# A change to a kernel

A Trainium2 kernel in raw Bass. Each change is traced through the code before it is run; then its result is given, and at the end why.

## The inputs

From the reference program:

~~~python
D_MODEL = 1024
BATCH = 1
SEQ = 128
DEPTH = 2
DEC_BATCH = 1
DEC_SEQ = 128
PAST_LEN = 128
GRID_W = 64
A_HEADS = 8
A_KV_HEADS = 2
A_HEAD_DIM = 64
A_WINDOW = 128
A_BLOCK = 128
ROPE_BASE = 10000.0
B_HEADS = 4
B_HEAD_DIM = 64
B_DECAY_RANK = 64
B_AAA_RANK = 64
B_GATE_RANK = 128
B_GN_EPS = 64e-5
C_HEADS = 4
C_KEY_DIM = 32
C_VAL_DIM = 64
C_GATE_RANK = 16
C_GATE_NORM = 16.0
C_CHUNK = 64
D_FF = 2816
N_EXPERTS = 8
TOP_K = 2
D_FF_EXPERT = 3584
LN_EPS = 1e-5
DN_ALPHA = (2.0 * DEPTH) ** 0.25
DN_BETA = (8.0 * DEPTH) ** -0.25
A_Q_W = A_HEADS * A_HEAD_DIM
A_KV_W = A_KV_HEADS * A_HEAD_DIM
B_W = B_HEADS * B_HEAD_DIM
C_K_W = C_HEADS * C_KEY_DIM
C_V_W = C_HEADS * C_VAL_DIM
IN_SPLITS = (A_Q_W, A_KV_W, A_KV_W, B_W, B_W, B_W, C_K_W, C_K_W, C_V_W, C_V_W, D_MODEL, D_MODEL, D_MODEL)
IN_W = sum(IN_SPLITS)
NEG_INF = -1e30
F32 = jnp.float32
kernel_name = "hybrid_prefix_swa_rwkv7_gla_diffusion_step"
~~~

The reference program's inputs, by name, type and shape:

~~~text
x_prompt: float32 [1, 128, 1024]
x_sample: float32 [1, 128, 1024]
cache_attn_k: float32 [1, 2, 128, 2, 64]
cache_attn_v: float32 [1, 2, 128, 2, 64]
state_rwkv: float32 [1, 2, 2, 4, 64, 64]
state_gla: float32 [1, 2, 2, 4, 32, 64]
c: float32 [1, 1024]
c_ctx: float32 [1024]
w_ada: float32 [2, 1024, 6144]
b_ada: float32 [2, 6144]
w_in: float32 [2, 1024, 5376]
attn_sink: float32 [2, 8]
rwkv_w0: float32 [2, 2, 256]
rwkv_w_a: float32 [2, 2, 1024, 64]
rwkv_w_b: float32 [2, 2, 64, 256]
rwkv_a0: float32 [2, 2, 256]
rwkv_a_a: float32 [2, 2, 1024, 64]
rwkv_a_b: float32 [2, 2, 64, 256]
rwkv_g_a: float32 [2, 1024, 128]
rwkv_g_b: float32 [2, 128, 256]
rwkv_k_k: float32 [2, 256]
rwkv_k_a: float32 [2, 256]
rwkv_r_k: float32 [2, 4, 64]
rwkv_ln_g: float32 [2, 256]
rwkv_ln_b: float32 [2, 256]
gla_gate_a: float32 [2, 2, 1024, 16]
gla_gate_b: float32 [2, 2, 16, 128]
gla_gate_bias: float32 [2, 2, 128]
gla_norm_g: float32 [2, 64]
w_up_a: float32 [2, 512, 1024]
w_up_b: float32 [2, 256, 1024]
w_up_c: float32 [2, 256, 1024]
w_out: float32 [2, 1024, 1024]
ln1_g: float32 [2, 1024]
ln1_b: float32 [2, 1024]
ln2_g: float32 [2, 1024]
ln2_b: float32 [2, 1024]
ffn_w_gate: float32 [1, 1024, 2816]
ffn_w_up: float32 [1, 1024, 2816]
ffn_w_down: float32 [1, 2816, 1024]
moe_router: float32 [1, 1024, 8]
moe_w_gate: float32 [1, 8, 1024, 3584]
moe_w_up: float32 [1, 8, 1024, 3584]
moe_w_down: float32 [1, 8, 3584, 1024]
~~~

## The kernel

This version passes the check below. Parts that the changes do not touch are left out, as marked.

~~~python
from contextlib import ExitStack
import numpy as np
import concourse.bass as bass
from concourse import mybir
ALU = mybir.AluOpType
ACT = mybir.ActivationFunctionType
# ... lines 7 to 12 stand in the diff
TOK = 2 * P
L = 2
TW = 256
RING = 6
FF = 2816
FFE = 3584
# ... lines 19 to 25 stand in the diff
LEVELS = 6
SMALL = ["decay_rate", "gate_gla"]
FIRST = SMALL + ["q0", "q1", "kv", "br", "bk", "bv", "cqk", "cv", "cog"]
GATES = [f"gate{i}" for i in range(12)]
PROJ = FIRST + GATES
ADA_TILES = 6 * D // TW
# ... lines 32 to 39 left out
def build_constants():
# ... lines 41 to 43 left out
    def add(name, a):
        CST[name] = (sum(x.shape[1] for x in parts), a.shape[1])
        parts.append(a.astype(np.float32))
# ... lines 47 to 53 left out
    first, second = row < 64, row >= 64
# ... lines 55 to 68 left out
    ang = (pos[dim // 32][:, :] * inv[dim % 16][:, None]).astype(np.float32)
    add("cos", np.cos(ang))
    add("sin", np.sin(ang))
    same = row // 32 == col // 32
# ... lines 73 to 78 stand in the diff
def build_program(nc, ins, outs):
    ctx = ExitStack()
    with ctx:
        def sb(name, shape, dt=F32):
            return ctx.enter_context(nc.sbuf_tensor(name, shape, dt))
        used_names = {}
        def sem(name):
            if name not in used_names:
                used_names[name] = ctx.enter_context(nc.semaphore(name))
            return used_names[name]
# ... lines 89 to 91 left out
        hT = sb("hT", [P, KC, TOK])
# ... lines 93 to 110 left out
        router = sb("router", [P, KC, NE])
# ... lines 112 to 125 left out
        oaT = sb("oaT", [P, 4, TOK])
        obT = sb("obT", [P, 2, TOK])
        ocT = sb("ocT", [P, 2, TOK])
        WORK, WIDE = 8832, 9600
# ... lines 130 to 138 stand in the diff
        def ada_rows(t, n):
            return t[32 * (n % 2):32 * (n % 2) + 2, 0:TW]
        def C(name):
            a, n = CST[name]
            return cst[:, a:a + n]
# ... lines 144 to 149 left out
        def carver(area, size, start=0):
            at = [start]
            def cut(*shape):
                a, n = at[0], int(np.prod(shape))
                assert a + n <= size, (a, n, size)
                at[0] = a + n
                return shaped(area[:, a:a + n], shape)
            return cut
        def bk(i, *shape):
            return shaped(bank[i][:, 0:int(np.prod(shape))], shape)
        cut = carver(work, WORK)
# ... lines 161 to 164 left out
        cut = carver(work, WORK)
# ... lines 166 to 169 left out
        cut = carver(wide, WIDE)
# ... lines 171 to 178 left out
        cut = carver(wide, WIDE, shared)
# ... lines 180 to 182 left out
        cut = carver(work, WORK)
        glog, gtm = cut(512), cut(512)
        EG, EGn, Qh = cut(4, P), cut(4, P), cut(P)
        Qx, KcG, attT = cut(4, 4, P), cut(4, P), cut(4, 4, P)
        K2g, K2gn, s0gc, ecg = cut(2, P), cut(2, P), cut(2, 64), cut(2)
        oc, gsq = cut(512), cut(512)
        sg = carver(wide, WIDE)(24, TOK)
        cut = carver(work, WORK)
# ... lines 191 to 200 stand in the diff
            if name == "decay_rate":
                return [((slice(None), 64 * d + 128 * a, 64), ins[w][l, d].rearrange("(c p) n -> p c n", p=P))
                        for a, w in enumerate(["rwkv_w_a", "rwkv_a_a"]) for d in range(2)]
            if name == "gate_gla":
                return [((slice(None), 0, P), ins["rwkv_g_a"][l].rearrange("(c p) n -> p c n", p=P))] + [
                    ((slice(None), P + 16 * d, 16), ins["gla_gate_a"][l, d].rearrange("(c p) n -> p c n", p=P))
# ... lines 207 to 213 left out
        def slot8(s):
            return ring[:, s, :].rearrange("p (c n) -> p c n", c=KC)
        def slot2(s):
            return ring[:, s, :].rearrange("p (c n) -> p c n", c=2)
# ... lines 218 to 223 left out
        def tile_number(l, name):
            return MIX_BASE[l] + MIX[l].index(name) + 1
# ... lines 226 to 233 left out
        def evacuated(eng, l, name):
            who, k = evac_at[name]
            eng.wait_ge(sem(f"ev_{who}"), (EV_ACT if who == "act" else EV_DVE) * l + k)
        def dense_loop(eng, unit):
            for par in range(2):
                unit(0, par, par, par, True)
            with eng.Fori(1, DENSE_UNITS // 2) as i:
# ... lines 241 to 256 stand in the diff
                              ("w0row", w0row), ("glbrow", glbrow), ("sinkB", sinkB), ("router", router)]:
                sp.dma_start(dst[:], ins[name]).then_inc(sem("params_in"), 16)
            def layer_params(l):
                if l > 0:
                    sp.wait_ge(sem("gla_out"), l)
                for name, dst in [("wbB", wbB), ("abB", abB), ("gbw", gbw), ("glb", glb), ("s0r", s0r),
                                  ("s0g", s0g), ("kcT", kcT), ("vc", vc)]:
                    sp.dma_start(dst[:], ins[name][:, l]).then_inc(sem("layer_in"), 16)
            layer_params(0)
            ada = ins["w_ada"].rearrange("l (c p) n -> p l c n", p=P)
            for n in range(ADA_FIRST):
                if n >= RING:
                    sp.wait_ge(sem("ada_used"), n + 1 - RING)
                sp.dma_start(slot8(n % RING), ada[:, 0, :, n * TW:(n + 1) * TW]).then_inc(sem(f"ada_full{n % RING}"), 16)
            def mixer_tiles(l):
                for i, name in enumerate(MIX[l]):
                    s = i % RING
                    if i >= RING:
                        sp.wait_ge(sem("tile_used"), MIX_BASE[l] + i - RING + 1)
                    elif l == 0:
                        sp.wait_ge(sem("ada_used"), ADA_FIRST - RING + s + 1)
                    else:
                        sp.wait_ge(sem("dense_gu_used" if s % 3 < 2 else "dense_d_used"),
# ... lines 280 to 285 left out
                    elif name in PROJ:
                        for (_, c0, cn), src in w_tile(l, name):
                            sp.dma_start(slot8(s)[:, :, c0:c0 + cn], src).then_inc(full, 16)
                    elif name.startswith("up_a"):
                        j0 = 2 * int(name[-1])
                        wa = ins["w_up_a"][l].rearrange("(g j d) n -> g d j n", g=2, j=4)
                        for g in range(2):
                            sp.dma_start(slot2(s)[64 * g:64 * g + 64], wa[g, :, j0:j0 + 2, :]).then_inc(full, 16)
                    else:
                        if name in ("up_b", "up_c"):
                            w = ins["w_" + name][l]
                        else:
                            w = ins["w_out"][l][int(name[-1]) * 256:int(name[-1]) * 256 + 256, :]
                        sp.dma_start(slot2(s), w.rearrange("(c p) n -> p c n", p=P)).then_inc(full, 16)
            def unit_loads(kind, u, par, gate, up, down):
                for k, src in enumerate([gate, up, down]):
                    s = 3 * par + k
                    if u is None:
                        l = int(kind == "moe")
# ... lines 305 to 311 stand in the diff
            du = ins["ffn_w_up"][0].rearrange("(c p) n -> p c n", p=P)
            dd = ins["ffn_w_down"][0].rearrange("(u c p) n -> p u c n", p=P, c=2)
            def dense_unit(e, r, u, par, first=False):
                cols = bass.ds(u * TW, TW)
                unit_loads("dense", None if first else u, par, dg[:, :, cols], du[:, :, cols],
                           dd[:, bass.ds(u, 1)].rearrange("p u c n -> p (u c) n"))
            dense_loop(sp, dense_unit)
            layer_params(1)
            mixer_tiles(1)
            mg = ins["moe_w_gate"][0].rearrange("e (c p) n -> p e c n", p=P)
            mu = ins["moe_w_up"][0].rearrange("e (c p) n -> p e c n", p=P)
            md = ins["moe_w_down"][0].rearrange("e (u c p) n -> p (e u) c n", p=P, c=2)
            def moe_unit(e, r, u, par, first=False):
                cols = bass.ds(r * TW, TW)
# ... lines 326 to 333 stand in the diff
        @block.gpsimd
        def _(pool):
            for l in range(L):
# ... lines 337 to 351 left out
        def _(pe):
            mm = nc.tensor.matmul
            ident = C("ident")
            def acc(out, pairs, **kw):
                for n, (a, b) in enumerate(pairs):
                    last = mm(out, a, b, start=(n == 0), stop=(n == len(pairs) - 1), **kw)
                return last
            pe.wait_ge(sem("silu_c"), 1)
            def ada_tile(n, s, full, used):
# ... lines 361 to 363 left out
                acc(ada_rows(bank[0], n), [(cS[:, c, :], slot8(s)[:, c, :])
                                           for c in range(KC)]).then_inc(used, 1)
# ... lines 366 to 378 left out
            def early_tiles(count):
                for _ in range(count):
# ... lines 381 to 386 left out
                    ada_tile(n, s, (sem(f"mix_full{s}"), full), sem("tile_used"))
# ... lines 388 to 391 left out
            def project(l, names):
                if names is FIRST:
                    pe.wait_ge(sem("h_ready"), 2 * l + 1)
                for name in names:
# ... lines 396 to 420 left out
                    last.then_inc(sem("tile_used"), 1)
            def attention(l):
# ... lines 423 to 425 left out
                mm(bank[3][:, 0:P], C("rot"), kT[:, P:TOK], start=True, stop=True).then_inc(sem("rot_done"), 1)
# ... lines 427 to 567 left out
            def rwkv_norm(l):
                mm(bank[2][:, :], C("blkm"), yT[:, :, :], start=True, stop=True).then_inc(sem("gn_mean"), 1)
                pe.wait_ge(sem("gn_sq"), l + 1)
                mm(bank[3][:, :], C("blkm"), rtmp, start=True, stop=True).then_inc(sem("gn_var"), 1)
            def gla(l):
# ... lines 573 to 609 left out
                mm(bank[5][:, :], C("blkm"), gsq, start=True, stop=True).then_inc(sem("gms_done"), 1)
            def rows_outer(l, tiles, src, first_bank):
                n = 0
                for name in tiles:
# ... lines 614 to 621 left out
                    last.then_inc(sem("tile_used"), 1)
# ... lines 623 to 632 left out
            def layer_norm(n):
                pe.wait_ge(sem("ln_y"), n + 1)
                acc(bank[0][:, 0:TOK], [(C("mean_d"), yLN[:, m, :]) for m in range(KC)]).then_inc(sem("ln_mean"), 1)
                pe.wait_ge(sem("ln_sq"), n + 1)
                acc(bank[1][:, 0:TOK], [(C("mean_d"), mtmp[:, m, :]) for m in range(KC)]).then_inc(sem("ln_var"), 1)
            def gate_up(kind, par, k):
                pe.wait_ge(sem(f"{kind}_full{3 * par}"), k * 16)
                for h in range(2):
                    acc(bk(2 * par, 2, TOK)[:, h, :], [(slot8(3 * par)[:, c, P * h:P * h + P], hT[:, c, :])
                                                       for c in range(KC)])
                pe.wait_ge(sem(f"{kind}_full{3 * par + 1}"), k * 16)
                for h in range(2):
                    last = acc(bk(2 * par + 1, 2, TOK)[:, h, :], [(slot8(3 * par + 1)[:, c, P * h:P * h + P], hT[:, c, :])
                                                                  for c in range(KC)])
                last.then_inc(sem(f"{kind}_gu_used"), 1)
            def down(kind, par, k, hid_count):
                pe.wait_ge(sem(f"{kind}_full{3 * par + 2}"), k * 16)
                pe.wait_ge(sem(f"{kind}_hid"), hid_count)
                for c in range(2):
                    for m in range(KC):
# ... lines 653 to 673 stand in the diff
                gate_up(kind, 0, 1)
                def turn(i):
                    for par in (1, 0):
                        if par == 0 or not isinstance(i, int):
                            pe.wait_ge(sem(f"{kind}_hid"), i * 2 + (0 if par else 1))
# ... lines 679 to 693 stand in the diff
                rwkv_inputs(l)
                for st in range(2):
                    rwkv_stream(l, st)
                rwkv_norm(l)
                gla(l)
# ... lines 699 to 705 stand in the diff
            af = nc.scalar.activation
            steps = [0]
            def chained(ins):
                steps[0] += 1
                ins.then_inc(sem("act_chain"), 1)
                act.wait_ge(sem("act_chain"), steps[0])
            act.wait_ge(sem("params_in"), 10 * 16)
            af(cS[:], cT[:], ACT.Sigmoid).then_inc(sem("sig_c"), 1)
            def ada_row(n):
                act.wait_ge(sem("ada_used") if n < ADA_FIRST else sem("tile_used"),
# ... lines 716 to 722 left out
            def square_root(buf):
                roots[0] += 1
                act.wait_ge(sem("root_in"), roots[0])
                af(buf, buf, ACT.Sqrt).then_inc(sem("root_out"), 1)
            def project(l, names):
                for name in names:
                    if EVAC[name] != "act" and name != "cog":
                        continue
                    act.wait_ge(sem("tile_used"), tile_number(l, name))
                    b = bk(PROJ.index(name) % 2, 2, TOK)
                    done = sem("ev_act")
                    if name == "decay_rate":
                        af(tanhT[:], b[:, 0, :], ACT.Tanh)
                        af(aaT[:], b[:, 1, :], ACT.Copy).then_inc(done, 1)
                    elif name == "gate_gla":
                        af(sgaT[:], b[:, 0, :], ACT.Sigmoid)
                        af(glaT[:], b[0:32, 1, :], ACT.Copy).then_inc(done, 1)
                    elif name == "cog":
                        af(ogs[:], b, ACT.Sigmoid).then_inc(sem("sig_og"), 1)
                    elif name in GATES:
                        i = GATES.index(name)
                        af(sg[:, 2 * i:2 * i + 2, :], b, ACT.Sigmoid).then_inc(done, 1)
                    else:
                        dst = {"br": rT, "bv": vT, "cv": cv}[name]
                        af(dst[:], b, ACT.Copy).then_inc(done, 1)
            def attention(l):
# ... lines 749 to 755 left out
                af(esink, esink, ACT.Exp).then_inc(sem("probs_exp"), 1)
# ... lines 757 to 760 left out
            def rwkv(l):
# ... lines 762 to 768 left out
                af(gT, bk(6, 2, TOK), ACT.Copy).then_inc(sem("rw_act"), 1)
                square_root(rtmp2)
                for st in range(2):
                    k = 2 * l + st + 1
                    act.wait_ge(sem("cum_done"), k)
                    if st == 1:
                        af(ecr, bank[4][:, 0:4], ACT.Exp).then_inc(sem("center_ready"), 1)
                    for d in range(2):
                        b = bk(2 + d, 2, 2, P)
                        af(Ep[d], b, ACT.Exp)
                        af(En[d], b[:, :, 0, :], ACT.Exp, scale=-1.0).then_inc(sem("decays_ready"), 1)
# ... lines 780 to 783 left out
                    for d in range(2):
                        act.wait_ge(sem("x_done"), 2 * (k - 1) + d + 1)
                        af(Xs[d], bank[2 + d][:, 0:256], ACT.Copy).then_inc(sem("xs_ready"), 1)
                    for d in range(2):
                        act.wait_ge(sem("u_done"), 2 * (k - 1) + d + 1)
                        af(nU[d], bank[4 + d][:, 0:256], ACT.Copy, scale=-1.0).then_inc(sem("nu_ready"), 1)
                    act.wait_ge(sem("y_done"), k)
                    af(yT[:, :, P * st:P * st + P], bk(6, 2, P), ACT.Copy).then_inc(sem("yT_ready"), 1)
                square_root(rtmp2)
            def gla(l):
                act.wait_ge(sem("gabs_ready"), l + 1)
                chained(af(glog, glog, ACT.Exp))
                af(glog, glog, ACT.Ln, bias=1.0).then_inc(sem("gln_ready"), 1)
                act.wait_ge(sem("gcum_done"), l + 1)
                af(ecg, bank[4][:, 0:2], ACT.Exp)
                af(EG, bk(3, 4, P), ACT.Exp)
                af(EGn, bk(3, 4, P), ACT.Exp, scale=-1.0).then_inc(sem("gdecay_ready"), 1)
            def unit_sigmoid(kind):
                def unit(e, r, u, par, first=False):
                    act.wait_ge(sem(f"{kind}_gu_used"), u + 1)
                    if not first:
# ... lines 805 to 810 stand in the diff
                rwkv(l)
                gla(l)
                square_root(gtm)
                project(l, GATES)
                square_root(rstd)
# ... lines 816 to 824 stand in the diff
            v = nc.vector
            steps = [0]
            def chained(ins):
                steps[0] += 1
                ins.then_inc(sem("dve_chain"), 1)
                dve.wait_ge(sem("dve_chain"), steps[0])
            mul = lambda o, a, b: v.tensor_tensor(o, a, b, ALU.mult)
            add = lambda o, a, b: v.tensor_tensor(o, a, b, ALU.add)
            sub = lambda o, a, b: v.tensor_tensor(o, a, b, ALU.subtract)
            def scaled(o, a, s1, s2=None):
                return v.tensor_scalar(o, a, s1, s2, ALU.mult, ALU.add) if s2 is not None else \
                    v.tensor_scalar(o, a, s1, None, ALU.mult)
# ... lines 837 to 842 left out
            def inverse_root(buf, source, eps):
                roots[0] += 1
                v.tensor_scalar(buf, source, eps, None, ALU.add).then_inc(sem("root_in"), 1)
# ... lines 846 to 852 left out
            mul(cS[:], cS[:], cT[:]).then_inc(sem("silu_c"), 1)
# ... lines 854 to 862 left out
            def modulate(l, sub_layer):
# ... lines 864 to 867 left out
                last.then_inc(sem("h_ready"), 1)
            def project(l):
                for name in FIRST:
                    if EVAC[name] != "dve":
                        continue
                    dve.wait_ge(sem("tile_used"), tile_number(l, name))
# ... lines 874 to 893 left out
            def attention(l):
# ... lines 895 to 921 left out
                scaled(mneg, mneg, -1.0).then_inc(sem("max_ready"), 1)
# ... lines 923 to 926 left out
                mul(pL, pL, over(den[:, 8:16], 256, 2)).then_inc(sem("probs_ready"), 1)
# ... lines 928 to 934 left out
            def rwkv_inputs(l):
                evacuated(dve, l, "bv")
                par = lambda i: rv[:, l, i:i + 1]
# ... lines 938 to 962 left out
            def rwkv_stream(l, st):
                k = 2 * l + st + 1
                cols = slice(P * st, P * st + P)
# ... lines 966 to 970 left out
                for d in range(2):
# ... lines 972 to 980 left out
                    mul(KcR[d], ktT[:, d, :, cols], En[d]).then_inc(sem("khat_ready"), 1)
                for d in range(2):
# ... lines 983 to 993 left out
                    add(TmT[d], TmT[d], over(C("ident"), 4)).then_inc(sem("mats_read"), 1)
                for j in range(1, LEVELS + 1):
                    n = (k - 1) * LEVELS + j
                    for d in range(2):
                        dve.wait_ge(sem(f"inv_MT{d}"), n)
                        mul(P1[d], bk(2 + 3 * d, 4, P), over(C(f"lv{j}"), 4)).then_inc(sem(f"inv_P{d}"), 1)
                    for d in range(2):
# ... lines 1001 to 1003 left out
                        sub(TmT[d], TmT[d], bk(4 + 3 * d, 4, P)).then_inc(sem(f"inv_T{d}"), 1)
# ... lines 1005 to 1017 left out
            def rwkv_norm(l):
                dve.wait_ge(sem("gn_mean"), l + 1)
                chained(sub(yT, yT, bk(2, 2, TOK)))
                mul(rtmp, yT, yT).then_inc(sem("gn_sq"), 1)
# ... lines 1022 to 1028 left out
                mul(obT[:], yT, gT).then_inc(sem("rwkv_out"), 1)
            def gla(l):
# ... lines 1031 to 1033 left out
                sub(glog, gtm, glog).then_inc(sem("gabs_ready"), 1)
                dve.wait_ge(sem("gln_ready"), l + 1)
                sub(glog, gtm, glog).then_inc(sem("glog_ready"), 1)
                dve.wait_ge(sem("gdecay_ready"), l + 1)
                for st in range(2):
                    for d in range(2):
                        x = 2 * st + d
                        cols = slice(P * st, P * st + P)
# ... lines 1042 to 1058 left out
                mul(gsq, oc, oc).then_inc(sem("gsq_ready"), 1)
# ... lines 1060 to 1068 left out
            def merge(l):
                evacuated(dve, l, "gate11")
                for br, tile in enumerate(["up_a1", "up_b", "up_c"]):
                    dve.wait_ge(sem("tile_used"), tile_number(l, tile))
                    if br > 0:
                        dve.wait_ge(sem("up_read"), 3 * l + br)
                    for b in range(4):
                        ps = bk((4 if br == 1 else 0) + b, 2, TOK)
                        gate = sg[:, 8 * br + 2 * b:8 * br + 2 * b + 2, :]
                        last = mul((merged if br == 0 else mtmp)[:, 2 * b:2 * b + 2, :], ps, gate)
                    if br > 0:
                        chained(last)
# ... lines 1081 to 1093 stand in the diff
                dve.wait_ge(sem("ln_mean"), n + 1)
                chained(sub(yLN, yLN, over(bank[0][:, 0:TOK], KC)))
                mul(mtmp, yLN, yLN).then_inc(sem("ln_sq"), 1)
                dve.wait_ge(sem("ln_var"), n + 1)
                inverse_root(rstd, bank[1][:, 0:TOK], LN_EPS)
                chained(mul(yLN, yLN, over(rstd, KC)))
                for m in range(KC):
                    last = scaled(xT[:, m, :], yLN[:, m, :], lnp[:, l, 2 * half, m:m + 1],
                                  lnp[:, l, 2 * half + 1, m:m + 1])
                if last_norm:
                    last.then_inc(sem("y_ready"), 1)
                else:
                    chained(last)
            def unit_hidden(kind):
                def unit(e, r, u, par, first=False):
# ... lines 1109 to 1126 stand in the diff
                    last = v.tensor_copy(lg[:, st, :], bank[st][:, 0:NE])
                chained(last)
                for st in range(2):
                    last = v.max(top8[:, st, :], lg[:, st, :])
# ... lines 1131 to 1160 stand in the diff
                attention(l)
                rwkv_inputs(l)
                for st in range(2):
# ... lines 1164 to 1166 left out
                    take_modulations(0, 24, 48, 0)
                    take_modulations(1, 0, 48, 48)
                    v.memset(zeros[:, 0:1], 0.0).then_inc(sem("mod_read"), 1)
# ... lines 1170 to 1186 stand in the diff
        a = a.reshape(a.shape[:-1] + (a.shape[-1] // P, P))
        return np.ascontiguousarray(np.moveaxis(a, -1, 0))
    g = {}
    xs = np.concatenate([x["x_prompt"][0], x["x_sample"][0]], 0)
# ... lines 1191 to 1195 left out
    rows = [chunks(x["rwkv_a0"]).reshape(P, L, 4)]
# ... lines 1197 to 1207 left out
    def on_diagonal(a):
        _, nd, r, n = a.shape
# ... lines 1210 to 1229 left out
def kernel(**inputs):
# ... lines 1231 to 1235 left out
    ins = {n: nc.dram_tensor(f"in_{n}", a.shape, mybir.dt.from_np(a.dtype), kind="ExternalInput").ap()
# ... lines 1237 to 1245 left out
~~~

## The check

Each version is built for the chip and then run in the instruction-level simulator with its race detector on. The run must end, and the outputs must be finite and agree with the reference within bounds. A version can fail by a data race, a semaphore race, a deadlock, NaN or inf, wrong values, a read of memory that it has not written, or a refusal by the build. The simulator fills memory that was never written with NaN and refuses most reads of bytes that still belong to an earlier tile. The race detector takes semaphore waits and drains, with what follows from them, as order. Queue order serves between TensorE's matmuls and transposes, except in the row-tile case below; on another engine it does not order a compute instruction's write after an earlier compute instruction's read, whatever the distance. It also counts as data races, when nothing orders them, two engines on one PSUM bank and 32-partition quadrant, reads included; two matmuls from different row tiles of one tiling mode into one bank and quadrant; and two Pool instructions in which different Q7 cores both read or both write the same 16 partitions, the cores being counted from each operand's start partition. A wait on an engine's compute instruction covers its earlier compute instructions. Most reads of SBUF or PSUM bytes last written under another tensor's name are refused, padding included.

## Change 1, to the kernel above

~~~diff
--- before.py
+++ after.py
@@ -7,6 +7,7 @@
 AX = mybir.AxisListType
 F32 = mybir.dt.float32
 U32 = mybir.dt.uint32
+I32 = mybir.dt.int32
 P = 128
 D = 1024
 KC = D // P
@@ -19,7 +20,7 @@
 NE = 8
 DENSE_UNITS = FF // TW
 EXPERT_UNITS = FFE // TW
-MOE_UNITS = NE * EXPERT_UNITS
+OVER = 3
 LN_EPS = 1e-5
 GN_EPS = 64e-5
 ALPHA = (2.0 * L) ** 0.25
@@ -73,6 +74,7 @@
     add("rot", 1.0 * (same & (row + 16 == col)) - 1.0 * (same & (row == col + 16)))
     add("hm64", (t[:, None] // 64 == np.arange(2)[None]))
     add("hm32", (t[:, None] // 32 == np.arange(4)[None]))
+    add("iota", np.broadcast_to(t, (P, P)))
     add("iota8", np.broadcast_to(np.arange(8), (P, 8)))
     return np.concatenate(parts, 1)
 NCST = build_constants().shape[1]
@@ -130,9 +132,9 @@
         work = sb("work", [P, WORK])
         wide = sb("wide", [P, WIDE])
         rowbuf = sb("rowbuf", [2, 2, TW])
-        small = sb("small", [P, 64])
         zeros = sb("zeros", [P, 512])
         idxu = sb("idxu", [P, 2, 8], U32)
+        passes_i = sb("passes_i", [P, OVER + 1], I32)
         fstate = sb("fstate", [P, 2, 2, P])
         gstate = sb("gstate", [P, 2, 256])
         bank = [ctx.enter_context(nc.psum_tensor(f"bank{i}", [P, 512], F32)) for i in range(8)]
@@ -191,10 +193,15 @@
         merged, mtmp, yLN, rstd = cut(KC, TOK), cut(KC, TOK), cut(KC, TOK), cut(TOK)
         cut = carver(work, WORK)
         hid, sgt = [cut(2, TOK) for _ in range(2)], [cut(2, TOK) for _ in range(2)]
+        cut = carver(work, WORK)
+        xgT, ysb, selT = cut(KC, P), cut(D), cut(TOK)
+        sel, selg = cut(2, P), cut(2, P)
+        mhid, mhidT, msig = ([cut(TW) for _ in range(2)] for _ in range(3))
         cut = carver(wide, WIDE)
-        gateB, diag = cut(NE, TOK), cut(2, NE, P)
-        cut = carver(small, 64)
-        lg, top8, idxf, gts = cut(2, 8), cut(2, 8), cut(2, 8), cut(2, 8)
+        accT, hN = cut(KC, TOK), cut(2, D)
+        lg, top8, idxf, gts, pick2, member, slotno = (cut(2, 8) for _ in range(7))
+        gap, crowded, rank, onehot = cut(2, 2), cut(8), cut(8), cut(8)
+        rtab, ptab, gtab, evf = cut(2, 8), cut(2, NE + OVER + 1), cut(2, NE + OVER + 1), cut(OVER + 1)
         block = ctx.enter_context(nc.Block())
         def w_tile(l, name):
             w_in = ins["w_in"][l].rearrange("(c p) n -> p c n", p=P)
@@ -241,16 +248,9 @@
                 for par in range(2):
                     unit(0, i * 2 + par, i * 2 + par, par)
             unit(0, DENSE_UNITS - 1, DENSE_UNITS - 1, 0)
-        def moe_loop(eng, unit):
-            for par in range(2):
-                unit(0, par, par, par, True)
-            with eng.Fori(1, EXPERT_UNITS // 2) as i:
-                for par in range(2):
-                    unit(0, i * 2 + par, i * 2 + par, par)
-            with eng.Fori(1, NE) as e:
-                with eng.Fori(0, EXPERT_UNITS // 2) as i:
-                    for par in range(2):
-                        unit(e, i * 2 + par, e * EXPERT_UNITS + i * 2 + par, par)
+        def second_passes(eng):
+            eng.wait_ge(sem("passes_known"), 1)
+            return eng.value_load(passes_i[0:1, 0:1], min_val=0, max_val=OVER)
         @block.sync
         def _(sp):
             for name, dst in [("cT", cT), ("cst", cst), ("xT", xT), ("bada", bada), ("lnp", lnp), ("rv", rv),
@@ -305,7 +305,7 @@
                         last = max(i for i in range(MIX_TILES[l]) if i % RING == s)
                         sp.wait_ge(sem("tile_used"), MIX_BASE[l] + last + 1)
                     elif k != 1:
-                        sp.wait_ge(sem(f"{kind}_{'gu' if k == 0 else 'd'}_used"), u - 1)
+                        sp.wait_ge(sem(f"{kind}_{'gu' if k == 0 else 'd'}_used"), u - 1 + 2 * (kind == "moe"))
                     sp.dma_start(slot8(s) if k < 2 else slot2(s), src).then_inc(sem(f"{kind}_full{s}"), 16)
             mixer_tiles(0)
             dg = ins["ffn_w_gate"][0].rearrange("(c p) n -> p c n", p=P)
@@ -326,8 +326,23 @@
                 unit_loads("moe", None if first else u, par,
                            mg[:, bass.ds(e, 1), :, cols].rearrange("p e c n -> p (e c) n"),
                            mu[:, bass.ds(e, 1), :, cols].rearrange("p e c n -> p (e c) n"),
-                           md[:, bass.ds(u, 1)].rearrange("p u c n -> p (u c) n"))
-            moe_loop(sp, moe_unit)
+                           md[:, bass.ds(e * EXPERT_UNITS + r, 1)].rearrange("p u c n -> p (u c) n"))
+            for par in range(2):
+                moe_unit(0, par, par, par, True)
+            with sp.Fori(1, EXPERT_UNITS // 2) as i:
+                for par in range(2):
+                    moe_unit(0, i * 2 + par, i * 2 + par, par)
+            with sp.Fori(1, NE) as e:
+                with sp.Fori(0, EXPERT_UNITS // 2) as i:
+                    for par in range(2):
+                        moe_unit(e, i * 2 + par, e * EXPERT_UNITS + i * 2 + par, par)
+            n_over = second_passes(sp)
+            with sp.If(n_over > 0):
+                with sp.Fori(0, n_over) as j:
+                    expert = sp.value_load(passes_i[0:1, bass.ds(j + 1, 1)], min_val=0, max_val=NE - 1)
+                    with sp.Fori(0, EXPERT_UNITS // 2) as i:
+                        for par in range(2):
+                            moe_unit(expert, i * 2 + par, (j + NE) * EXPERT_UNITS + i * 2 + par, par)
             sp.wait_ge(sem("y_ready"), 1)
             sp.dma_start(outs["yT"], xT[:]).then_inc(sem("stored"), 16)
             sp.wait_ge(sem("stored"), 16)
@@ -653,21 +668,9 @@
                         last = mm(bk(4 + m // 2, 2, TOK)[:, m % 2, :], slot2(3 * par + 2)[:, c, P * m:P * m + P],
                                   hid[par][:, c, :], start=False, stop=False, skip_group_check=True)
                 last.then_inc(sem(f"{kind}_d_used"), 1)
-            def channel_mixer(l):
-                pe.wait_ge(sem("h_ready"), 2 * l + 2)
-                kind, units = ("dense", DENSE_UNITS) if l == 0 else ("moe", MOE_UNITS)
-                if l == 1:
-                    for st in range(2):
-                        last = acc(bank[st][:, 0:NE], [(hT[:, c, P * st:P * st + P], router[:, c, :])
-                                                       for c in range(KC)])
-                    last.then_inc(sem("logits_done"), 1)
-                    pe.wait_ge(sem("diag_ready"), 1)
-                    for st in range(2):
-                        for q in range(2):
-                            last = mm(bank[4 + 2 * st + q][:, :], C("ones"), diag[:, st, 4 * q:4 * q + 4, :],
-                                      start=True, stop=True)
-                    last.then_inc(sem("gates_done"), 1)
-                    pe.wait_ge(sem("gateB_ready"), 1)
+            def dense_mixer():
+                kind, units = "dense", DENSE_UNITS
+                pe.wait_ge(sem("h_ready"), 2)
                 for b in range(4):
                     mm(bank[4 + b][:, :], zeros[:, 0:P], zeros[:, :], start=True, stop=False,
                        skip_group_check=True)
@@ -679,15 +682,95 @@
                         gate_up(kind, par, i + (1 if par else 2))
                         down(kind, 1 - par, i + 1, i * 2 + (1 if par else 2))
                 turn(0)
-                with pe.Fori(1, (units - 1) // 2) as i:
+                with pe.Fori(1, units // 2) as i:
                     turn(i)
-                if units % 2 == 0:
-                    pe.wait_ge(sem(f"{kind}_hid"), units - 2)
-                    gate_up(kind, 1, units // 2)
-                    down(kind, 0, units // 2, units - 1)
-                    down(kind, 1, units // 2, units)
-                else:
-                    down(kind, 0, (units + 1) // 2, units)
+                down(kind, 0, (units + 1) // 2, units)
+            def expert_mixer():
+                pe.wait_ge(sem("h_ready"), 4)
+                for st in range(2):
+                    last = acc(bank[st][:, 0:NE], [(hT[:, c, P * st:P * st + P], router[:, c, :]) for c in range(KC)])
+                last.then_inc(sem("logits_done"), 1)
+                for st in range(2):
+                    for m in range(KC):
+                        last = nc.tensor.transpose(bk(4 + 2 * st + m // 4, 4, P)[:, m % 4, :],
+                                                   hT[:, m, P * st:P * st + P], ident)
+                last.then_inc(sem("hN_done"), 1)
+                pe.wait_ge(sem("member_ready"), 1)
+                before = C("mask0")[:, 0:P]
+                mm(bank[2][:, 0:NE], before, member[:, 0, :], start=True, stop=True)
+                acc(bank[2][:, NE:2 * NE], [(before, member[:, 1, :]), (C("ones"), member[:, 0, :])])
+                acc(bank[2][:, 2 * NE:3 * NE], [(C("ones"), member[:, 0, :]), (C("ones"), member[:, 1, :])])\
+                    .then_inc(sem("slots_done"), 1)
+                pe.wait_ge(sem("hN_ready"), 1)
+                pe.sem_inc(sem("moe_gu_used"), 2)
+                pe.sem_inc(sem("moe_d_used"), 2)
+                def gather(p):
+                    pe.wait_ge(sem("moe_sel"), p + 1)
+                    for m in range(KC):
+                        last = acc(bk(6 + m // 4, 4, P)[:, m % 4, :],
+                                   [(hN[:, st, P * m:P * m + P], sel[:, st, :]) for st in range(2)])
+                    last.then_inc(sem("moe_xg_done"), 1)
+                def turn_selection():
+                    for st in range(2):
+                        last = nc.tensor.transpose(bank[1][:, P * st:P * st + P], selg[:, st, :], ident)
+                    last.then_inc(sem("moe_selT_done"), 1)
+                def rows(k, par, p, u):
+                    pe.wait_ge(sem(f"moe_full{3 * par + k}"), u[1] * 16)
+                    if k == 0:
+                        pe.wait_ge(sem("moe_hid"), u[0] + 1)
+                    last = acc(bank[par][:, TW * k:TW * k + TW], [(xgT[:, c, :], slot8(3 * par + k)[:, c, :])
+                                                                  for c in range(KC)])
+                    if k == 1:
+                        last.then_inc(sem("moe_gu_used"), 1)
+                def turn_hidden(par, u):
+                    pe.wait_ge(sem("moe_hid"), u[0] + 3)
+                    pe.wait_ge(sem("moe_hidT"), u[0] + 1)
+                    for c in range(2):
+                        last = nc.tensor.transpose(bank[2 + par][:, P * c:P * c + P], mhid[par][:, P * c:P * c + P], ident)
+                    last.then_inc(sem("moe_turned"), 1)
+                def down_rows(par, u, first=False, final=False):
+                    pe.wait_ge(sem(f"moe_full{3 * par + 2}"), u[1] * 16)
+                    pe.wait_ge(sem("moe_hidT"), u[0] + 3)
+                    for c in range(2):
+                        for h in range(2):
+                            last = mm(bank[4 + h][:, :], mhidT[par][:, P * c:P * c + P],
+                                      slot2(3 * par + 2)[:, c, 512 * h:512 * h + 512], start=(first and c == 0),
+                                      stop=(final and c == 1), skip_group_check=True)
+                    last.then_inc(sem("moe_d_used"), 1)
+                def step(par, p, here, ahead, first=False):
+                    rows(0, 1 - par, p, ahead)
+                    turn_hidden(par, here)
+                    rows(1, 1 - par, p, ahead)
+                    down_rows(par, here, first)
+                gather(0)
+                turn_selection()
+                n_pass = second_passes(pe) + NE
+                H = EXPERT_UNITS // 2
+                with pe.Fori(0, n_pass) as p:
+                    def unit(k, i=0):
+                        return p * EXPERT_UNITS + (i * 2 + k), p * H + (i + (k // 2 + 1))
+                    pe.wait_ge(sem("moe_xg"), p + 1)
+                    rows(0, 0, p, unit(0))
+                    rows(1, 0, p, unit(0))
+                    pe.wait_ge(sem("moe_selT"), p + 1)
+                    pe.wait_ge(sem("moe_acc"), p * 4 + 1)
+                    pe.wait_ge(sem("moe_y"), p + 1)
+                    step(0, p, unit(0), unit(1), first=True)
+                    with pe.Fori(0, H - 1) as i:
+                        step(1, p, unit(1, i), unit(2, i))
+                        step(0, p, unit(2, i), unit(3, i))
+                    gather(p + 1)
+                    turn_hidden(1, unit(EXPERT_UNITS - 1))
+                    down_rows(1, unit(EXPERT_UNITS - 1), final=True)
+                    pe.wait_ge(sem("moe_xg"), p + 2)
+                    pe.wait_ge(sem("moe_y"), p + 2)
+                    for b in range(4):
+                        for h in range(2):
+                            m = 2 * b + h
+                            last = mm(bk([2, 3, 6, 7][b], 2, TOK)[:, h, :], ysb[:, P * m:P * m + P], selT,
+                                      start=True, stop=True)
+                        last.then_inc(sem("moe_back"), 1)
+                    turn_selection()
             for l in range(L):
                 project(l, FIRST)
                 attention(l)
@@ -699,7 +782,7 @@
                 project(l, GATES)
                 merge(l)
                 layer_norm(2 * l)
-                channel_mixer(l)
+                dense_mixer() if l == 0 else expert_mixer()
                 layer_norm(2 * l + 1)
         @block.scalar
         def _(act):
@@ -805,6 +888,45 @@
                         act.wait_ge(sem(f"{kind}_hid"), u - 1)
                     af(sgt[par], bk(2 * par, 2, TOK), ACT.Sigmoid).then_inc(sem(f"{kind}_sig"), 1)
                 return unit
+            def experts():
+                act.wait_ge(sem("gap_ready"), 1)
+                af(gap[:, 0, :], gap[:, 0, :], ACT.Exp).then_inc(sem("gap_exp"), 1)
+                act.wait_ge(sem("hN_done"), 1)
+                for b in range(4):
+                    last = af(hN[:, b // 2, 512 * (b % 2):512 * (b % 2) + 512], bank[4 + b][:, :], ACT.Copy)
+                last.then_inc(sem("hN_ready"), 1)
+                act.sem_inc(sem("moe_hidT"), 2)
+                def take_gathered(p):
+                    act.wait_ge(sem("moe_xg_done"), p + 1)
+                    for b in range(2):
+                        last = af(xgT[:, 4 * b:4 * b + 4, :], bk(6 + b, 4, P), ACT.Copy)
+                    last.then_inc(sem("moe_xg"), 1)
+                def take_selection(p):
+                    act.wait_ge(sem("moe_selT_done"), p + 1)
+                    af(selT, bank[1][:, 0:TOK], ACT.Copy).then_inc(sem("moe_selT"), 1)
+                def sigmoid(par, u):
+                    act.wait_ge(sem("moe_gu_used"), u + 3)
+                    act.wait_ge(sem("moe_hid"), u + 1)
+                    af(msig[par], bank[par][:, 0:TW], ACT.Sigmoid).then_inc(sem("moe_sig"), 1)
+                def take_hidden(par, u):
+                    act.wait_ge(sem("moe_turned"), u + 1)
+                    act.wait_ge(sem("moe_d_used"), u + 1)
+                    af(mhidT[par], bank[2 + par][:, 0:TW], ACT.Copy).then_inc(sem("moe_hidT"), 1)
+                take_gathered(0)
+                take_selection(0)
+                n_pass = second_passes(act) + NE
+                with act.Fori(0, n_pass) as p:
+                    u = p * EXPERT_UNITS
+                    sigmoid(0, u)
+                    take_hidden(0, u)
+                    sigmoid(1, u + 1)
+                    with act.Fori(0, EXPERT_UNITS // 2 - 1) as i:
+                        for k in (1, 2):
+                            take_hidden(k % 2, u + i * 2 + k)
+                            sigmoid(1 - k % 2, u + i * 2 + (k + 1))
+                    take_gathered(p + 1)
+                    take_hidden(1, u + (EXPERT_UNITS - 1))
+                    take_selection(p + 1)
             for l in range(L):
                 project(l, FIRST)
                 attention(l)
@@ -816,9 +938,7 @@
                 if l == 0:
                     dense_loop(act, unit_sigmoid("dense"))
                 else:
-                    act.wait_ge(sem("gap_ready"), 1)
-                    af(small[:, 0:2], small[:, 0:2], ACT.Exp).then_inc(sem("gap_exp"), 1)
-                    moe_loop(act, unit_sigmoid("moe"))
+                    experts()
                 square_root(rstd)
         @block.vector
         def _(dve):
@@ -1081,13 +1201,14 @@
                         last = add(merged, merged, mtmp)
                     last.then_inc(sem("up_read"), 1)
                 chained(v.tensor_scalar(xT[:], xT[:], ALPHA, None, ALU.mult))
-            def layer_norm(n, tile_sem, tile_count, last_norm=False):
+            def layer_norm(n, last_norm=False):
                 l, half = n // 2, n % 2
-                dve.wait_ge(sem(tile_sem), tile_count)
+                def f(m, cols):
+                    return accT[:, m, cols] if last_norm else bk(4 + m // 2, 2, TOK)[:, m % 2, cols]
                 for m in range(KC):
                     for st in range(2):
                         cols = slice(P * st, P * st + P)
-                        last = v.scalar_tensor_tensor(yLN[:, m, cols], bk(4 + m // 2, 2, TOK)[:, m % 2, cols],
+                        last = v.scalar_tensor_tensor(yLN[:, m, cols], f(m, cols),
                                                       mod[:, l, 24 * half + 16 + m, st:st + 1], xT[:, m, cols],
                                                       ALU.mult, ALU.add)
                 last.then_inc(sem("ln_y"), 1)
@@ -1109,18 +1230,10 @@
                     dve.wait_ge(sem(f"{kind}_sig"), u + 1)
                     if not first:
                         dve.wait_ge(sem(f"{kind}_d_used"), u - 1)
-                    hop(kind, u, mul(sgt[par], sgt[par], bk(2 * par, 2, TOK)), 0)
-                    ins = mul(hid[par], sgt[par], bk(2 * par + 1, 2, TOK))
-                    if kind == "moe":
-                        hop(kind, u, ins, 1)
-                        gate = gateB[:, bass.ds(e, 1), :].to_broadcast([P, 2, TOK])
-                        ins = mul(hid[par], hid[par], gate)
-                    ins.then_inc(sem(f"{kind}_hid"), 1)
+                    mul(sgt[par], sgt[par], bk(2 * par, 2, TOK)).then_inc(sem("dense_step"), 1)
+                    dve.wait_ge(sem("dense_step"), u + 1)
+                    mul(hid[par], sgt[par], bk(2 * par + 1, 2, TOK)).then_inc(sem(f"{kind}_hid"), 1)
                 return unit
-            def hop(kind, u, ins, k):
-                per = 2 if kind == "moe" else 1
-                ins.then_inc(sem(f"{kind}_step"), 1)
-                dve.wait_ge(sem(f"{kind}_step"), u * per + (k + 1))
             def route():
                 dve.wait_ge(sem("logits_done"), 1)
                 for st in range(2):
@@ -1131,30 +1244,81 @@
                 chained(last)
                 for st in range(2):
                     last = v.max_index(idxu[:, st, :], top8[:, st, :], lg[:, st, :])
+                sub(gap[:, 0, :], top8[:, :, 1], top8[:, :, 0]).then_inc(sem("gap_ready"), 1)
+                dve.wait_ge(sem("gap_ready"), 1)
+                chained(v.tensor_copy(idxf, idxu[:]))
+                for st in range(2):
+                    v.tensor_scalar(lg[:, st, :], C("iota8"), idxf[:, st, 0:1], None, ALU.is_equal)
+                    last = v.tensor_scalar(pick2[:, st, :], C("iota8"), idxf[:, st, 1:2], None, ALU.is_equal)
                 chained(last)
-                v.tensor_copy(idxf, idxu[:])
-                sub(small[:, 0:2], top8[:, :, 1], top8[:, :, 0]).then_inc(sem("gap_ready"), 1)
+                add(member, lg, pick2).then_inc(sem("member_ready"), 1)
                 dve.wait_ge(sem("gap_exp"), 1)
-                chained(v.tensor_scalar(small[:, 2:4], small[:, 0:2], 1.0, None, ALU.add))
-                chained(v.reciprocal(small[:, 2:4], small[:, 2:4]))
-                chained(mul(small[:, 0:2], small[:, 0:2], small[:, 2:4]))
-                for st in range(2):
-                    v.tensor_scalar(gts[:, st, :], C("iota8"), idxf[:, st, 0:1], small[:, 2 + st:3 + st],
-                                    ALU.is_equal, ALU.mult)
-                    last = v.tensor_scalar(top8[:, st, :], C("iota8"), idxf[:, st, 1:2], small[:, st:st + 1],
-                                           ALU.is_equal, ALU.mult)
-                chained(last)
-                chained(add(gts, gts, top8))
-                for st in range(2):
-                    for e in range(NE):
-                        last = scaled(diag[:, st, e, :], C("ident"), gts[:, st, e:e + 1])
-                last.then_inc(sem("diag_ready"), 1)
-                dve.wait_ge(sem("gates_done"), 1)
-                for st in range(2):
-                    for q in range(2):
-                        last = v.tensor_copy(gateB[:, 4 * q:4 * q + 4, P * st:P * st + P],
-                                             bk(4 + 2 * st + q, 4, P))
-                last.then_inc(sem("gateB_ready"), 1)
+                chained(v.tensor_scalar(gap[:, 1, :], gap[:, 0, :], 1.0, None, ALU.add))
+                chained(v.reciprocal(gap[:, 1, :], gap[:, 1, :]))
+                chained(mul(gap[:, 0, :], gap[:, 0, :], gap[:, 1, :]))
+                chained(mul(gts, lg, over_last(gap[:, 1, :])))
+                chained(mul(pick2, pick2, over_last(gap[:, 0, :])))
+                chained(add(gts, gts, pick2))
+                v.memset(ptab, -1.0)
+                chained(v.memset(gtab, 0.0))
+                dve.wait_ge(sem("slots_done"), 1)
+                slots = bk(2, 3, NE)
+                v.scalar_tensor_tensor(slotno, slots[:, 0:2, :], 1.0, member, ALU.add, ALU.mult)
+                chained(v.tensor_scalar(crowded, slots[:, 2, :], float(P), None, ALU.is_gt))
+                v.tensor_scalar(ptab[:, :, 0:NE], slotno, -1.0, None, ALU.add)
+                chained(v.tensor_copy(gtab[:, :, 0:NE], gts))
+                chained(v.memset(rank, 0.0))
+                for e in range(1, NE):
+                    chained(add(rank[:, e:e + 1], rank[:, e - 1:e], crowded[:, e - 1:e]))
+                chained(v.tensor_reduce(evf[:, 0:1], crowded, AX.X, ALU.add))
+                chained(v.scalar_tensor_tensor(slotno, member, -float(P), slotno, ALU.mult, ALU.add))
+                for j in range(OVER):
+                    chained(v.scalar_tensor_tensor(onehot, rank, float(j), crowded, ALU.is_equal, ALU.mult))
+                    for table, source in ((ptab, slotno), (gtab, gts)):
+                        chained(mul(rtab, source, onehot.unsqueeze(1).to_broadcast([P, 2, NE])))
+                        chained(v.tensor_reduce(table[:, :, NE + j], rtab, AX.X, ALU.add))
+                    chained(v.tensor_scalar(ptab[:, :, NE + j], ptab[:, :, NE + j], -1.0, None, ALU.add))
+                    chained(mul(rtab[:, 0, :], C("iota8"), onehot))
+                    chained(v.tensor_reduce(evf[:, j + 1:j + 2], rtab[:, 0, :], AX.X, ALU.add))
+                v.tensor_copy(passes_i[:], evf).then_inc(sem("passes_known"), 1)
+            def over_last(a):
+                return a.unsqueeze(2).to_broadcast([P, 2, NE])
+            def experts():
+                v.memset(accT, 0.0).then_inc(sem("moe_acc"), 1)
+                dve.sem_inc(sem("moe_hid"), 2)
+                dve.sem_inc(sem("moe_y"), 1)
+                def select(p):
+                    place = ptab[:, :, bass.ds(p, 1)].to_broadcast([P, 2, P])
+                    gate = gtab[:, :, bass.ds(p, 1)].to_broadcast([P, 2, P])
+                    v.tensor_tensor(sel, over_streams(C("iota")), place, ALU.is_equal).then_inc(sem("moe_match"), 1)
+                    dve.wait_ge(sem("moe_match"), p + 1)
+                    mul(selg, sel, gate).then_inc(sem("moe_sel"), 1)
+                def over_streams(a):
+                    return a.unsqueeze(1).to_broadcast([P, 2, P])
+                def hidden(par, u):
+                    dve.wait_ge(sem("moe_sig"), u + 1)
+                    dve.wait_ge(sem("moe_hidT"), u + 1)
+                    mul(msig[par], msig[par], bank[par][:, 0:TW]).then_inc(sem("moe_silu"), 1)
+                    dve.wait_ge(sem("moe_silu"), u + 1)
+                    mul(mhid[par], msig[par], bank[par][:, TW:2 * TW]).then_inc(sem("moe_hid"), 1)
+                select(0)
+                n_pass = second_passes(dve) + NE
+                with dve.Fori(0, n_pass) as p:
+                    dve.wait_ge(sem("moe_selT_done"), p + 1)
+                    select(p + 1)
+                    with dve.Fori(0, EXPERT_UNITS // 2) as i:
+                        for par in range(2):
+                            hidden(par, p * EXPERT_UNITS + i * 2 + par)
+                    dve.wait_ge(sem("moe_d_used"), (p + 1) * EXPERT_UNITS + 2)
+                    v.tensor_copy(ysb[:, 0:512], bank[4][:, :])
+                    v.tensor_copy(ysb[:, 512:1024], bank[5][:, :]).then_inc(sem("moe_y"), 1)
+                    dve.wait_ge(sem("moe_acc"), p * 4 + 1)
+                    for b in range(4):
+                        dve.wait_ge(sem("moe_back"), p * 4 + (b + 1))
+                        add(accT[:, 2 * b:2 * b + 2, :], accT[:, 2 * b:2 * b + 2, :], bk([2, 3, 6, 7][b], 2, TOK))\
+                            .then_inc(sem("moe_acc"), 1)
+                dve.wait_ge(sem("moe_acc"), n_pass * 4 + 1)
+                dve.wait_ge(sem("moe_selT"), n_pass + 1)
             for l in range(L):
                 modulate(l, 0)
                 project(l)
@@ -1170,17 +1334,19 @@
                 rwkv_norm(l)
                 gla(l)
                 merge(l)
-                layer_norm(2 * l, "tile_used", tile_number(l, "out3"))
+                dve.wait_ge(sem("tile_used"), tile_number(l, "out3"))
+                layer_norm(2 * l)
                 modulate(l, 1)
                 dve.wait_ge(sem("h_ready"), 2 * l + 2)
                 v.tensor_scalar(xT[:], xT[:], ALPHA, None, ALU.mult)
                 if l == 0:
                     dense_loop(dve, unit_hidden("dense"))
-                    layer_norm(1, "dense_d_used", DENSE_UNITS)
+                    dve.wait_ge(sem("dense_d_used"), DENSE_UNITS)
+                    layer_norm(1)
                 else:
                     route()
-                    moe_loop(dve, unit_hidden("moe"))
-                    layer_norm(3, "moe_d_used", MOE_UNITS, last_norm=True)
+                    experts()
+                    layer_norm(3, last_norm=True)
 def lay_out(x):
     def chunks(a):
         a = np.asarray(a)
~~~

### Trace

1. Hunks in order.
   - I32, `OVER = 3`, and constant `iota`.
   - `small` becomes `passes_i` (I32, 4 columns).
   - Work carve: xgT, ysb, selT, sel, selg, mhid, mhidT, msig. Wide carve: accT, hN, tables.
   - `moe_loop` becomes `second_passes`.
   - SP: MoE waits gain 2, and an `If`/`Fori` tail is added.
   - PE: `dense_mixer`, `expert_mixer` (banks 0-7, `moe_*` semaphores).
   - ACT: `experts`.
   - DVE: `layer_norm` source and moved waits, `unit_hidden`, `route`, `experts`.

2. Carves. In work: xgT 0-1024, ysb 1024-2048, selT to 2304, sel to 2560, selg to 2816, mhid to 3328, mhidT to 3840, msig to 4352, under 8832. In wide: accT and hN take 4096 floats, and the tables are well under 9600. SBUF changes by +512 for iota, +16 for `passes_i` and -256 for `small`, so growth is small.

3. Dense path. FF/TW = 11 units. `pe.Fori(1, units // 2)` gives 1..4, as (11-1)//2 did, and the tail is `down(0, 6, 11)`. `dense_step` waits u+1, the old hop with per = 1. The `layer_norm` waits reappear before the calls (`tile_used`, `dense_d_used` 11). Nothing is lost.

4. Route on DVE. Is `lg` overwritten while `max_index` reads it? The wait on `gap_ready` 1 follows a later DVE instruction and covers it. `member` is added after `chained(last)`. `pick2` is rewritten only after three chained gap operations. ACT's Exp on gap sits between `gap_ready` and `gap_exp`. `ptab` and `gtab` memsets are chained before the columns are written. `slotno` is covered by the chained `crowded`.

5. Slots. Bank 2 holds three finished groups in columns 0-8, 8-16, 16-24. Each `start` clears bits for the bank, as the Trainium skill's PSUM page says, but no earlier group is still open, and the two-matmul groups run consecutively. (count+1)*member-1 gives a place, or -1 for a non-member. The definition of `mask0` is left out, so whether its first 128 columns hold the strict order cannot be read here.

6. Capacity. 256 tokens times 2 is 512 assignments. A crowded expert has at least 129, so at most 3 are crowded and `OVER = 3` suffices. An expert has at most 256 tokens, so the second pass at place-128 covers the rest; first-pass tokens go negative. An unused extra column becomes 0-1 = -1. `select(n_pass)` reaches column 11 of 12, which the memset filled.

7. Start of the MoE. Transposes write banks 4-7 after `h_ready` 4, which follows DVE's last reads of them. ACT copies after `hN_done`, and PE gathers into 6 and 7 after `hN_ready`. The `turn_selection` write to bank 1 follows `member_ready`, hence DVE's read of logits. ACT fills hN before PE reads it, and sel and selg precede `moe_sel`.

8. Credits. Does any wait count one unit off? `moe_gu_used`, `moe_d_used`, `moe_hid` and `moe_hidT` start at 2, `moe_y` at 1.
   - SP at u = 2: gate waits 2-1+2 = 3, so unit 0 is done; down is the same.
   - At u = 14, 15 is 2+13, so unit 12, the same slot, is done.
   - The up tile follows the gate wait, whose increment comes after both row groups.
   - Each semaphore is incremented by one engine only, and the sequencer increment precedes that engine's unit increments.

9. Unit u = 0 on PE. Counts are `unit(0)` = (0, 1), `unit(1)` = (1, 1), `unit(2, 0)` = (2, 2), `unit(3, 0)` = (3, 2), and at i = 5 `unit(3)` = (13, 7). `unit(13)` is (13, 7), matching seven loads per parity and pass. `rows(0)` waits `moe_hid` u+1, meaning DVE finished unit u-2 on that bank. ACT's sigmoid waits gu u+3, after both halves. DVE waits `moe_sig`, so ACT and DVE never read one bank together.

10. Transposed hidden. PE writes bank 2+par after hid u+3 and hidT u+1; ACT copies it after `moe_turned` u+1 and d_used u+1, so the old mhidT was consumed. DVE rewrites mhid only after hidT u+1. `down_rows` needs hidT u+3. PE does `rows(0)`, `turn_hidden`, `rows(1)`, `down`; ACT does sigmoid 0, take 0, sigmoid 1. Each dependency points backward, so no cycle appears.

11. Pass boundary, p = 0. DVE's `select(1)` waits `moe_selT_done` 1, after PE's gather and transposes, so sel and selg are free. PE gathers 1 into banks 6 and 7; ACT copies into xgT after `moe_xg_done` 2, later than every PE read of xgT. PE waits `moe_xg` 2 before writing back results there. Banks 2 and 3 were released by hidT for units 12 and 13. ysb follows `moe_y` 2 after d_used 16. `turn_selection` rewrites bank 1 after hid for unit 13.

12. Next pass, p = 1. PE waits `moe_selT` 2 before bank 1 is reused, `moe_acc` 5 before 2, 3, 6, 7 are reused, and `moe_y` 2 before `first=True` on banks 4 and 5. `unit(0)` in bank 0 waits hid 15, meaning unit 12 is done. Is accT read before an earlier add lands? The wait on p*4+1 closes it, and four adds raise it to 5.

13. Shapes. Gather yields [feature, slot]; rows yield [slot, 256]; transposes give [hidden, slot]; down gives [slot, 512] in each of banks 4 and 5; back uses ysb [slot, feature] with selT [slot, 256 tokens]. `selg` carries the gate weight. All operands are fp32, each matmul output is within one bank, and DVE takes one PSUM input at most.

14. Dynamic passes. `passes_known` follows every chained table write. All four engines load the same count. SP runs 112 + 14*n_over units and PE the same. Expert index j+1 ≤ 3 stays inside `passes_i`, whose unused entries are 0 from the reduce.

15. End. `layer_norm(3)` writes yLN over msig[1] and mtmp over selT, sel and selg. The waits on `moe_acc` n_pass*4+1 and `moe_selT` n_pass+1 cover PE's last back matmuls, the last gather and transposes, and ACT's last copy. Bank 1 is thus free for `ln_var`.

16. Weighing. No printed line leaves an access open. The riskiest is ACT overwriting xgT for the next pass while PE streams rows; `act.wait_ge(sem("moe_xg_done"), p + 1)`, incremented behind those rows, closes it. The residue is the unseen `mask0` and the builder's treatment of register loops. A pass is forecast.

Verdict before the run: it passes the check (chance of passing: 80 in 100).

### Result

The version passed the check.

## Why change 1 passed

A near version failed with a data race:

~~~text
RaceCondition: Single-core race (core 0)
WRITE(work) without proper synchronization with prior op WRITE(work) which is Activation instruction #467, but this WRITE is only synchronized with Activation instructions through #466.
Prior Instruction I-4728 : ACT Activation wait:S[moe_selT_done]>=R[Activation_tmp_4717] out=[dt.float32@work_set+2048:[[8832, 128], [1, 256]]] in=[dt.float32@bank1_set:[[512, 128], [1, 256]], 0, 1, 0] func=ActivationFunctionType.Copy  update:S[moe_selT]++1
[cut]
~~~

From that version to this one:

~~~diff
--- before.py
+++ after.py
@@ -1319,4 +1319,5 @@
                             .then_inc(sem("moe_acc"), 1)
                 dve.wait_ge(sem("moe_acc"), n_pass * 4 + 1)
+                dve.wait_ge(sem("moe_selT"), n_pass + 1)
             for l in range(L):
                 modulate(l, 0)
~~~

The tight place is the end of the last pass. `take_selection(p + 1)` makes ACT copy bank 1 into `selT`, at offset 2048 of `work`. No later pass uses that copy. `mtmp`, the second 2048-element cut of the same area, starts at 2048 too, and `layer_norm(3, last_norm=True)` has DVE write it with `mul(mtmp, yLN, yLN)`.

The wait `dve.wait_ge(sem("moe_acc"), n_pass * 4 + 1)` reaches ACT's instructions after its last sigmoid only through PE: the last `moe_back` follows a `down_rows` that waited for `moe_hidT`, so it covers ACT through the last `take_hidden` and not the copy after it. PE's own layer norm waits for no `moe_selT` either.

The line `dve.wait_ge(sem("moe_selT"), n_pass + 1)` closes this: that value arrives only when the last copy has completed. The near version lacks only this line. Its message names the ACT copy from bank 1 to `work_set+2048` that updates `moe_selT` as instruction #467, with the later write covered only through #466, likely the last `take_hidden`. It does not print the later write; `mtmp` is likely.

The deciding rule comes from the check and the message: a wait on an engine's compute instruction covers that one and its earlier compute instructions, not a later one.

On a chip. No chip run of this version is shown, and a pass in the simulator leaves that open.

The trace in hindsight. Step 15 decided it: it lays `mtmp` over `selT` and names the wait on `moe_selT` n_pass+1 as covering "ACT's last copy", the write in the near version's message. Step 16 ranks the `xgT` rewrite as riskiest, while the near run broke at step 15's place. Step 5 left open the contents of `mask0`, whose lines are left out, and step 16 the builder's treatment of register loops; the result settles both for this check's inputs.

To carry over. When a software-pipelined loop prefetches one stage past its last pass, check that whatever reuses the buffer is ordered after that final unused write: a wait that reaches only an earlier instruction of the same engine does not cover it.
